# A change to a kernel

A Trainium2 kernel in Tile. Each change is traced through the code before it is run; then its result is given, and at the end why.

## The inputs

From the reference program:

~~~python
D_MODEL = 1024
BATCH = 1
SEQ = 256
DEPTH = 2
HEAD_DIM = 64
Q_BLOCK = 128
NSA_HEADS = 8
NSA_KV_HEADS = 2
CMP_LEN = 32
CMP_STRIDE = 16
CMP_HIDDEN = 256
SLC_LEN = 64
SLC_TOPN = 16
NSA_WINDOW = 512
FORCE_SCORE = 1e4
SB_HEADS = 4
SWA_HEADS = 4
SWA_KV_HEADS = 2
SWA_WINDOW = 128
NUM_BUCKETS = 32
MAX_DISTANCE = 128
N_BIAS_HEADS = NSA_HEADS + SWA_HEADS
D_FF = 2816
NORM_EPS = 1e-6
NEG_INF = -1e30
N_BRANCHES = 3
SPLIT_SIZES = (
    NSA_HEADS * HEAD_DIM,
    NSA_KV_HEADS * HEAD_DIM, NSA_KV_HEADS * HEAD_DIM,
    NSA_KV_HEADS * HEAD_DIM, NSA_KV_HEADS * HEAD_DIM,
    NSA_KV_HEADS * HEAD_DIM, NSA_KV_HEADS * HEAD_DIM,
    3 * NSA_HEADS,
    SB_HEADS * HEAD_DIM, SB_HEADS * HEAD_DIM, SB_HEADS * HEAD_DIM,
    SWA_HEADS * HEAD_DIM, SWA_KV_HEADS * HEAD_DIM, SWA_KV_HEADS * HEAD_DIM,
    N_BRANCHES * D_MODEL,
)
D_IN = sum(SPLIT_SIZES)
SPLIT_POINTS = tuple(int(p) for p in np.cumsum(SPLIT_SIZES)[:-1])
GRID_W = 64
CTX_LEN = 256
EPS = 1e-6
def setup_inputs(seed=0):
    out = dict(first_inputs(seed))
    for name, value in second_inputs(seed + 1).items():
        if name != "x":
            out[name + "_2"] = value
    return out
def setup_inputs(seed=0):
    import zlib
    import numpy as np
    out = dict(_drawn_inputs(seed))
    spreads = {}
    factors = {'ffn1_norm': 3.906,
     'mix_norm': 3.49,
     'nsa_q_norm': 8.0,
     'nsa_k_norm': 8.0,
     'swa_q_norm': 8.0,
     'swa_k_norm': 8.0,
     'swa_sinks': 62.592,
     'ffn2_norm': 4.733,
     'norm_mix_g_2': 4.305,
     'norm_mlp_g_2': 25.041,
     'hy_conv_b_2': 4.547,
     'attn_sink_2': 8.0,
     'final_g_2': 20.576,
     'ret_log_rate_2': 27.712,
     'od_w_in_2': 8.0,
     'od_w_out_2': 8.0}
    for name, (base, spread) in spreads.items():
        noise = np.random.default_rng([zlib.crc32(name.encode()), seed]).standard_normal(out[name].shape)
        drawn = base * np.exp(spread * noise) if base else spread * noise
        out[name] = jnp.asarray(drawn.astype(out[name].dtype))
    for name, factor in factors.items():
        out[name] = (out[name] * factor).astype(out[name].dtype)
    return out
~~~

## The kernel

This version passes the check below. Parts that the changes do not touch are left out, as marked.

~~~python
import math
from contextlib import ExitStack
import numpy as np
import concourse.bacc as bacc
import concourse.bass as bass
import concourse.tile as tile
from concourse import mybir
from concourse.bass_utils import run_bass_kernel_spmd
F32 = mybir.dt.float32
F32R = mybir.dt.float32r
AF = mybir.ActivationFunctionType
ALU = mybir.AluOpType
# ... lines 13 to 15 left out
D = 1024
S = 256
F1 = 2816
F2 = 4096
NEG = -1e30
EPS = 1e-6
L = 256
HALF = (slice(0, 64), slice(64, 128))
# ... lines 24 to 30 stand in the diff
FFN_MORE = dict(wraw=3, whi=1, wlo=1)
MIX_MORE = dict(whi=1, wlo=1)
def consts():
    c = {}
    p = np.arange(128)
    c["ident"] = np.eye(128, dtype=np.float32)
# ... lines 37 to 78 left out
    ang = ((np.float32(2.0 * math.pi) * tl).astype(np.float32) * bands[None, :]).astype(np.float32).astype(np.float64)
    c["hyz"] = np.ascontiguousarray(np.concatenate([tl, np.cos(ang), -np.sin(ang)], 1).astype(np.float32).T)
    c["hyt"] = np.ascontiguousarray(-tl.reshape(2, 128).T)
    return c
class Net:
    def __init__(self, ctx, nc, tc, a):
# ... lines 85 to 97 stand in the diff
        return t
    def load_const(self, name):
        src = self.a["c_" + name]
        t = self.const.tile(list(src.shape), F32, name="k_" + name)
        self.nc.gpsimd.dma_start(t, src)
        return t
    def setup(self):
# ... lines 105 to 111 stand in the diff
        nc.sync.dma_start(self.x[:, :, 0:512], xs[:, :, 0:512])
        self.ident = self.const.tile([128, 128], F32, name="k_ident")
        nc.scalar.dma_start(self.ident, a["c_ident"])
        v0 = self.act.tile([16, 128], F32, name="v0")
        nc.scalar.dma_start(v0, a["ffn1_norm"].rearrange("l (k d) -> (l k) d", d=128))
        nc.sync.dma_start(self.x[:, :, 512:1024], xs[:, :, 512:1024])
        ps = self.tp.tile([128, 16], F32, name="tp")
        nc.tensor.transpose(ps, v0, self.ident[:16, :16])
# ... lines 120 to 125 left out
    def setup_loads(self):
        nc, a = self.nc, self.a
        ld = nc.gpsimd.dma_start
        va = self.act.tile([128, 128], F32, name="junk", bufs=2)
# ... lines 130 to 146 left out
        vb = self.act.tile([128, 128], F32, name="junk", bufs=2)
# ... lines 148 to 160 left out
    def setup_rest(self):
        nc = self.nc
        va, vb = self.raw_rows
        ps = self.tp.tile([128, 2, 128], F32, name="tp")
        nc.tensor.transpose(ps[:, 0], va, self.ident)
        nc.tensor.transpose(ps[:, 1], vb, self.ident)
# ... lines 167 to 172 left out
    def background(self, steps, tiles=1, wait=0):
        self.fill, self.rate = steps, len(steps) / tiles
        self.credit = -wait * self.rate
    def tick(self):
        self.credit += self.rate
        while self.fill and self.credit >= 1.0:
            self.credit -= 1.0
            self.fill.pop(0)()
    def drain_fill(self):
        while self.fill:
            self.fill.pop(0)()
    def gain(self, name, l):
        if name == "ffn1_norm":
            return self.v0[:, 8 * l:8 * l + 8]
# ... lines 187 to 193 stand in the diff
        return pool.tile(shape, F32 if name == "wraw" else F32R, name=name, bufs=bufs)
    def more_weights(self, pool=None, **k):
        self.more_pool, self.more, self.turn = pool, k, {}
    def wload(self, src, k0, nk, c0, cn):
        nc = self.nc
        shape = [128, 2, 512] if cn > 256 else [128, 4, 256]
        raw = self.wtile("wraw", shape)
        hi = self.wtile("whi", shape)
        lo = self.wtile("wlo", shape)
        sl = (slice(None), slice(0, nk), slice(0, cn))
# ... lines 204 to 215 stand in the diff
        step = 2 if cn > 256 else 4
        return [(k0, min(step, nk - k0)) for k0 in range(0, nk, step)]
    def gemm(self, lhs, nk, src, c0, cn, nt, k_base=0, mid=None, done=None, skew=(False, False), turn=0):
        nc = self.nc
        out = [self.acc.tile([128, 512], F32, name="acc") for _ in range(nt)]
# ... lines 221 to 246 stand in the diff
                nc.tensor.matmul(o, h, wl, start=False, stop=False)
                nc.tensor.matmul(o, l, wh, start=False, stop=kt == end)
                if done and kt == end:
                    done(t, out[t])
            i += n
        return out
    def gemm_t(self, hT, nk, src, c0, cn, tok, skew=False, whole=False):
        nc = self.nc
        nt = tok.stop - tok.start
        per = 512 // nt
        banks = [self.acc.tile([128, per, nt], F32, name="acc") for _ in range(cn // 128 // per)]
        out = [banks[c // per][:, c % per] for c in range(cn // 128)]
# ... lines 259 to 265 stand in the diff
            part = []
            for k0, m in plan[i:i + n]:
                hi, lo = self.wload(src, k0, m, c0, cn)
                part += [(k0 + j, hi[:, j], lo[:, j]) for j in range(m)]
            last = i + n == len(plan)
# ... lines 271 to 277 stand in the diff
                order = [(k, c, slice(0, nt)) for k in part for c in cols]
            for (kt, wh, wl), c, q in order:
                cs = slice(c * 128, c * 128 + 128)
                ts = slice(tok.start + q.start, tok.start + q.stop)
                o = out[c][:, q]
                st, en = kt == 0 and q.start == 0 and c % per == 0, kt == nk - 1
                nc.tensor.matmul(o, wh[:, cs], xh[:, kt, ts], start=st, stop=False, skip_group_check=skew_or_pair)
                nc.tensor.matmul(o, wl[:, cs], xh[:, kt, ts], start=False, stop=False, skip_group_check=skew_or_pair)
                nc.tensor.matmul(o, wh[:, cs], xl[:, kt, ts], start=False, stop=en, skip_group_check=skew_or_pair)
            i += n
        return (out, banks) if whole else out
    def rstd(self, ss, n, inv_n, out=None):
        nc = self.nc
        ms = self.sm.tile([128, 32], F32, name="ms")
        nc.vector.tensor_scalar(ms[:, :n], ss, inv_n, EPS, op0=ALU.mult, op1=ALU.add)
        r = out if out is not None else self.sm.tile([128, 32], F32, name="rs")
        nc.gpsimd.tensor_tensor(r[:, :n], ms[:, :n], self.mhalf[:, :n], op=ALU.pow)
        return r
    def row_stats(self, x, ss, i, nt=2, c0=0, cn=512):
        nc = self.nc
        for t in range(nt):
            junk = self.act.tile([128, 512], F32, name="junk", bufs=2)
            nc.scalar.activation(junk[:, :cn], x[:, t, c0:c0 + cn], AF.Square, accum_out=ss[:, t, i:i + 1])
    def row_rstd(self, ss):
        nt = ss.shape[1]
        s2 = self.sm.tile([128, 4], F32, name="s2")
        self.nc.vector.tensor_reduce(s2[:, :nt], ss, axis=AX.X, op=ALU.add)
        return self.rstd(s2[:, :nt], nt, 1.0 / D)
    def split_T(self, x, h, w, hi, lo):
        nc = self.nc
        for kp in (2 * h, 2 * h + 1):
            ps = self.tp.tile([128, 2, 256], F32, name="tp")
            for j in range(2):
                for t in range(2):
                    kt = 2 * kp + j
                    nc.tensor.transpose(ps[:, j, t * 128:t * 128 + 128], x[:, t, kt * 128:kt * 128 + 128], self.ident)
            if w is None:
                ks = slice(2 * kp, 2 * kp + 2)
                nc.scalar.copy(hi[:, ks], ps)
                nc.vector.tensor_sub(lo[:, ks], ps, hi[:, ks].bitcast(F32))
                continue
            for j in range(2):
                kt = 2 * kp + j
                nc.scalar.activation(hi[:, kt], ps[:, j], AF.Copy, scale=w[:, kt:kt + 1])
                nc.vector.scalar_tensor_tensor(lo[:, kt], ps[:, j], w[:, kt:kt + 1], hi[:, kt].bitcast(F32),
                                               op0=ALU.mult, op1=ALU.subtract)
    def prep(self, x, w):
        h = self.hp.tile([128, 2, 8, 256], F32R, name="hA")
        hi, lo = h[:, 0], h[:, 1]
        ss = self.sm.tile([128, 2, 2], F32, name="ss")
        def piece(c0, cn):
            h = c0 // 512
            self.split_T(x, h, w, hi, lo)
            self.row_stats(x, ss, h, c0=h * 512)
        def finish():
# ... lines 333 to 371 stand in the diff
                f()
        return piece, finish
    def residual(self, x, lhs, nk, src, f, nxt=None, first=None):
        nc = self.nc
        for h in range(2):
            def done(t, acc):
                xs = x[:, t, h * 512:h * 512 + 512]
                nc.vector.scalar_tensor_tensor(xs, acc, f, xs, op0=ALU.mult, op1=ALU.add)
            self.gemm(lhs, nk, src, h * 512, 512, 2, done=done, mid=(lambda: nxt[0](0, 512)) if nxt and h == 1 else None if h else first)
        if nxt:
            nxt[0](512, 512)
    def ffn(self, x, pre, wg, wu, wd, nxt, hook):
        nc, tc = self.nc, self.tc
        lhs, r = pre[1]()
        with tc.tile_pool(name="ffn", bufs=2) as fp, tc.tile_pool(name="fa", bufs=1) as self.ffp:
# ... lines 387 to 389 left out
            def turn(c0, cn, t, av):
                nb = cn // 128
                ps = self.tp.tile([128, 4, 128], F32, name="tp")
                for b in range(nb):
                    nc.tensor.transpose(ps[:, b], av[:, b * 128:b * 128 + 128], self.ident)
                sl = (slice(None), slice(c0 // 128, c0 // 128 + nb), slice(t * 128, t * 128 + 128))
                nc.scalar.copy(ahi[sl], ps[:, :nb])
                nc.vector.tensor_sub(alo[sl], ps[:, :nb], ahi[sl].bitcast(F32))
            late = []
            def turn_late():
                while late:
                    turn(*late.pop(0))
            for c0 in range(0, F1, 512):
                cn = min(512, F1 - c0)
                g = self.gemm(lhs, 8, wg, c0, cn, 2, mid=turn_late)
                u = self.gemm(lhs, 8, wu, c0, cn, 2)
                for t in range(2):
                    sg = fp.tile([128, 512], F32, name="sg")
                    nc.scalar.activation(sg[:, :cn], g[t][:, :cn], AF.Silu, scale=r[:, t:t + 1])
# ... lines 409 to 411 left out
                    late.append((c0, cn, t, av))
# ... lines 413 to 420 left out
    def bias_strips(self):
# ... lines 422 to 424 left out
        with self.tc.tile_pool(name="bs", bufs=1) as bp:
# ... lines 426 to 429 left out
            rb = bp.tile([32, 12], F32, name="rb")
            nc.sync.dma_start(rb, a["rel_bias"])
            ps = self.tp.tile([128, 512], F32, name="tp")
            nc.tensor.matmul(ps[:12, :384], rb, oh, start=True, stop=True)
            row = bp.tile([12, 384], F32, name="brow")
# ... lines 435 to 443 left out
    def head_stats(self, mp, src, n, r):
        nc = self.nc
        ss = self.sm.tile([128, 2, 8], F32, name="hs")
        for t in range(2):
            sq = self.act.tile([128, 8, 64], F32, name="junk", bufs=2)
# ... lines 449 to 456 left out
        acc = self.gemm(lhs, 8, w, c0, cn, 2)
# ... lines 458 to 469 left out
            ps = self.tp.tile([128, 2, 256], F32, name="tp")
# ... lines 471 to 503 left out
        hi = self.hp.tile([128, 8, 512], F32R, name="hA")
        lo = self.hp.tile([128, 8, 512], F32R, name="hB")
# ... lines 506 to 508 left out
        A = self.act.tile([128, 2, 2, 128], F32, name="junk", bufs=2)
        ide = self.ident.rearrange("p (i two) -> p two i", two=2)
        for kv in range(2):
            ps = self.tp.tile([128, 2, 2, 64], F32, name="tp")
# ... lines 513 to 523 left out
        hp = self.tp.tile([128, 256], F32, name="tp")
# ... lines 525 to 527 left out
        def part(kv, q):
            raw = self.wtile("wraw", [128, 4, 256])
            w1 = a["nsa_cmp_%s_w1" % "kv"[kv]][l].rearrange("(j p) m -> p j m", p=128)
            nc.sync.dma_start(raw, w1[:, q * 4:q * 4 + 4])
            for jj in range(4):
                j = q * 4 + jj
                c = 32 * (2 * (j % 2) + kv)
                nc.tensor.matmul(hp[c:c + 32], B[:, j, kv].rearrange("p g n -> p (g n)"), raw[:, jj],
                                 start=j < 2, stop=j >= 14)
# ... lines 537 to 539 left out
            pt = self.tp.tile([128, 2, 2, 32], F32, name="tp")
# ... lines 541 to 546 left out
            po = self.tp.tile([32, 2, 64], F32, name="tp")
# ... lines 548 to 563 left out
            ps = self.tp.tile([128, 2, 16], F32, name="tp")
# ... lines 565 to 572 left out
            ps = self.tp.tile([128, 2, 128], F32, name="tp")
# ... lines 574 to 580 left out
    def put_split(self, hi, lo, src):
        self.nc.scalar.copy(hi, src)
        self.nc.vector.tensor_sub(lo, src, hi.bitcast(F32))
    def nsa(self, mp, t, g, qT, strip, sc, vs, vw, vc, gates, yhi, ylo):
        nc = self.nc
        nk = 128 * (t + 1)
        nb = t + 1
        tok = slice(t * 128, t * 128 + 128)
        S = mp.tile([128, 4, 2, nk], F32, name="big", bufs=4)
        if t == 0:
            ps = [self.tp.tile([128, 2, 2, 128], F32, name="tp") for _ in HALF]
# ... lines 592 to 600 left out
                ps = [self.tp.tile([128, 2, 256], F32, name="tp") for _ in HALF]
# ... lines 602 to 607 left out
        psc = self.tp.tile([128, 2, 32], F32, name="tp")
# ... lines 609 to 617 left out
        sm = self.sm.tile([128, 12], F32, name="sme")
# ... lines 619 to 637 left out
        per = 4 // (2 * nb)
        for h0 in range(0, 4, per):
            ps = self.tp.tile([128, per, 2 * nb, 128], F32, name="tp")
# ... lines 641 to 649 left out
        psc = self.tp.tile([32, 4, 128], F32, name="tp")
# ... lines 651 to 654 left out
        y = self.tp.tile([128, 2, 128], F32, name="tp")
# ... lines 656 to 667 left out
        pa = [self.tp.tile([128, 2, 256], F32, name="tp") for _ in HALF]
        pb = [self.tp.tile([128, 2, 128], F32, name="tp") for _ in HALF]
# ... lines 670 to 682 left out
        nc.scalar.activation(E, E, AF.Exp, scale=-1.0)
# ... lines 684 to 687 left out
            ps = self.tp.tile([128, 2, 256], F32, name="tp")
# ... lines 689 to 691 left out
        ps = self.tp.tile([128, 4, 128], F32, name="tp")
# ... lines 693 to 695 left out
        y = self.tp.tile([128, 2, 256], F32, name="tp")
# ... lines 697 to 706 left out
    def swa(self, mp, t, wqT, strip, wv, sink, yhi, ylo):
        nc = self.nc
        nb = t + 1
        nk = 128 * nb
        tok = slice(t * 128, t * 128 + 128)
        S = mp.tile([128, 4, nk], F32, name="big", bufs=4)
        ps = [self.tp.tile([128, 2, nk], F32, name="tp") for _ in HALF]
# ... lines 714 to 718 left out
        w = self.softmax_sink(S, [S[:, h] for h in range(4)], sink)
# ... lines 720 to 722 left out
        per = 4 // nb
        for h0 in range(0, 4, per):
            ps = self.tp.tile([128, per, nb, 128], F32, name="tp")
            for j in range(per):
                for kb in range(nb):
                    nc.tensor.transpose(ps[:, j, kb], S[:, h0 + j, kb * 128:kb * 128 + 128], self.ident)
            nc.scalar.copy(PT[:, :, h0:h0 + per].rearrange("p b h t -> p h b t"), ps)
        y = self.tp.tile([128, 2, 128], F32, name="tp")
# ... lines 731 to 735 left out
        self.put_split(yhi[:, 6:8, tok], ylo[:, 6:8, tok], y)
    def softmax_sink(self, S, rows, sink):
# ... lines 738 to 740 left out
        nc.vector.tensor_tensor(mx, mx, sink, op=ALU.max)
        nm = self.sm.tile([128, 4], F32, name="snm")
        nc.vector.tensor_scalar(nm, mx, -1.0, None, op0=ALU.mult)
        sm = self.sm.tile([128, 4], F32, name="ssm")
        for h, row in enumerate(rows):
            nc.scalar.activation(row, row, AF.Exp, bias=nm[:, h:h + 1], accum_out=sm[:, h:h + 1])
        es = self.sm.tile([128, 4], F32, name="ses")
        nc.vector.tensor_add(es, sink, nm)
# ... lines 749 to 753 left out
    def mixer(self, x, l, pre, nxt):
        nc, tc, a = self.nc, self.tc, self.a
        lhs, r = pre[1]()
        gain = lambda n: self.va[:, self.vrow[n] + l:self.vrow[n] + l + 1]
        w = a["w_in"][l]
# ... lines 759 to 765 stand in the diff
            kv1 = self.nat(mp, w, 512, 512, lhs, r, "kv1")
            kd = self.normed_k(mp, kv1[:, :, 256:384], "kd")
            self.key_tiles(kd, lambda g: self.KT[:, g, 0], gain("nsa_k_norm"))
            vc = []
            self.background(self.compress(mp, kv1, l, vc), 18)
            sqk = self.nat(mp, w, 1304, 512, lhs, r, "sqk")
            skT = mp.tile([128, 2, 256], F32, name="skT")
            for i in range(2):
                ps = self.tp.tile([128, 2, 256], F32, name="tp")
                for j in range(2):
                    for t in range(2):
                        nc.tensor.transpose(ps[:, j, t * 128:t * 128 + 128], sqk[:, t, i * 256 + j * 128:i * 256 + j * 128 + 128], self.ident)
                if i == 0:
                    nc.vector.tensor_copy(self.SQ, ps)
                else:
                    nc.scalar.activation(skT, ps, AF.Copy, scale=0.125)
# ... lines 782 to 788 left out
            for t in range(2):
                self.swa(mp, t, wqT, ws, wkv[:, :, 128:256], sink, yhi, ylo)
# ... lines 791 to 802 left out
            nc.scalar.activation(gates.rearrange("p t b h -> p t (b h)"), kv2[:, :, 256:280], AF.Tanh, scale=0.5)
# ... lines 804 to 810 left out
            def gate(b, h):
                acc = self.gemm(lhs, 8, w, 2584 + b * 1024 + h * 512, 512, 2)
# ... lines 813 to 819 left out
            def merge(b, h):
                src, k0, nk = ups[b]
                acc = self.gemm(lambda kt, t: (yhi[:, kt, t * 128:t * 128 + 128], ylo[:, kt, t * 128:t * 128 + 128]),
# ... lines 823 to 852 left out
        nc.scalar.activation(th, cv, AF.Tanh, scale=0.5)
# ... lines 854 to 858 left out
        for tok in range(2):
# ... lines 860 to 887 left out
            ps = self.tp.tile([128, 256], F32, name="tp")
# ... lines 889 to 901 left out
        raw = self.act.tile([96, 128], F32, name="modraw", bufs=1)
        bias = self.act.tile([128, 128], F32, name="junk", bufs=2)[:96]
# ... lines 904 to 909 left out
        ps = self.tp.tile([128, 96], F32, name="tp")
# ... lines 911 to 913 left out
        for kind, n in ((1, "norm_mix_g_2"), (4, "norm_mlp_g_2")):
# ... lines 915 to 923 left out
    def add_gated(self, xs, acc, gate):
        nc = self.nc
        tmp = self.act.tile([128, 512], F32, name="junk", bufs=2)[:, :acc.shape[1]]
        nc.vector.tensor_mul(tmp, acc, gate)
        nc.vector.tensor_add(xs, xs, tmp)
# ... lines 929 to 941 left out
    def hyena_filter(self):
# ... lines 943 to 945 left out
        with tc.tile_pool(name="hyf", bufs=1) as hp:
# ... lines 947 to 956 left out
                ps = self.tp.tile([64, 256], F32, name="tp")
# ... lines 958 to 970 left out
                    ps = self.tp.tile([128, 512], F32, name="tp")
# ... lines 972 to 979 left out
            ps = self.tp.tile([128, 4], F32, name="tp")
# ... lines 981 to 992 left out
            pr = self.tp.tile([1, 512], F32, name="tp")
# ... lines 994 to 1004 left out
                    ps = self.tp.tile([128, 512], F32, name="tp")
# ... lines 1006 to 1009 left out
    def even(self, x, ctx, hT, m, new_hT):
# ... lines 1011 to 1014 left out
        with tc.tile_pool(name="even", bufs=1) as ep:
# ... lines 1016 to 1033 left out
                t1 = self.act.tile([128, 8, 2, 16], F32, name="junk", bufs=2)[:, :nh]
                t2 = self.act.tile([128, 8, 2, 16], F32, name="junk", bufs=2)[:, :nh]
# ... lines 1036 to 1049 left out
                ps = self.tp.tile([128, 512], F32, name="tp")
# ... lines 1051 to 1055 left out
                ps = self.tp.tile([128, 512], F32, name="tp")
# ... lines 1057 to 1063 left out
                y = self.tp.tile([128, 4, 128], F32, name="tp")
# ... lines 1065 to 1068 left out
                    rows = [self.tp.tile([128, nk], F32, name="tp") for _ in HALF]
# ... lines 1070 to 1093 left out
                        ps = self.tp.tile([128, per, nb, 128], F32, name="tp")
# ... lines 1095 to 1129 left out
                ps = self.tp.tile([128, 512], F32, name="tp")
# ... lines 1131 to 1140 left out
            for s in range(2):
# ... lines 1142 to 1147 left out
                        ps = self.acc.tile([128, 512], F32, name="acc")
# ... lines 1149 to 1151 left out
                    t1 = self.act.tile([128, 512], F32, name="junk", bufs=2)
                    t2 = self.act.tile([128, 512], F32, name="junk", bufs=2)
# ... lines 1154 to 1159 left out
                for cp in range(2):
                    ps = self.tp.tile([128, 2, 256], F32, name="tp")
                    tmp = self.act.tile([128, 2, 256], F32, name="junk", bufs=2)
# ... lines 1163 to 1171 left out
                    sl = (slice(None), slice(2 * cp, 2 * cp + 2), slice(s * 256, s * 256 + 256))
                    self.put_split(yhi[sl], ylo[sl], tmp)
            gt = ep.tile([128, 2, D], F32, name="b8", bufs=5)
            ga = [self.mod_row(None, 0, tok, 2, gt[:, tok]) for tok in range(2)]
            ylhs = lambda kt, t: (yhi[:, kt, t * 128:t * 128 + 128], ylo[:, kt, t * 128:t * 128 + 128])
            pres = [self.prep_mod(ctx, m, 1, 3, self.b8T(ep)), self.prep_mod(x, m, 0, 3, self.b8T(ep))]
            return self.out_gated(x, ctx, ylhs, 8, a["ev_w_out_2"][0], ga, pres, new_hT, turn=4)
# ... lines 1179 to 1181 left out
    def out_gated(self, x, ctx, lhs, nk, src, rows, pres=None, new_hT=None, after=None, turn=0):
        nt = 4 if ctx is not None else 2
        hT = None
        end = SPLIT[nt] if pres or after else [512]
        for c0, cn in zip([0] + [1024 - sum(end[i:]) for i in range(len(end))], [512] + end):
            last = c0 + cn == D and pres
            if last:
                hT = new_hT()
            def mid():
                for p in pres:
                    p[0](0, 512)
            def done(t, acc):
                if nt == 2:
# ... lines 1195 to 1212 stand in the diff
        w1, w2 = a["mlp_w1_2"][i], a["mlp_w2_2"][i]
        nt = 4 if ctx is not None else 2
        ntok = 128 * nt
        toks = slice(0, 512) if ctx is not None else slice(256, 512)
        nchunk = 4
        with tc.tile_pool(name="mlp", bufs=1) as mp:
            if ctx is not None:
                self.ffp = mp
                def bufs():
                    t = [mp.tile([128, 2, 1024], F32, name="xA%d" % j) for j in range(2)]
# ... lines 1223 to 1233 stand in the diff
                    for i, acc in enumerate(banks):
                        c = slice(i * n, i * n + n)
                        rl = mp.tile([128, n, ntok], F32, name="rl", bufs=2)
                        nc.scalar.activation(rl, acc, AF.Relu)
# ... lines 1238 to 1244 stand in the diff
                pres = make_pres(mp) if last and make_pres else None
                hT2 = self.out_gated(x, ctx, lhs, nchunk * 4, w2[r0:r0 + nchunk * 512], rows, pres, new_hT, after if last else None)
        return hT2
    def odd(self, x, hT, m, new_hT):
        nc, tc, a = self.nc, self.tc, self.a
        w = a["od_w_in_2"][0]
        xh, xl = hT
        lhs = lambda kt, t: (xh[:, kt, t * 128:t * 128 + 128], xl[:, kt, t * 128:t * 128 + 128])
        lat = lambda kt, t: lhs(kt, t + 2)
        with tc.tile_pool(name="odd", bufs=1) as op:
            yhi = op.tile([128, 16, 256], F32R, name="yhi")
            ylo = op.tile([128, 16, 256], F32R, name="ylo")
# ... lines 1257 to 1263 stand in the diff
                Vh = op.tile([128, 4, 512], F32R, name="Vh")
                Vl = op.tile([128, 4, 512], F32R, name="Vl")
                acc = self.gemm(lhs, 8, w, 2048 + h * 512, 512, 4, skew=(h == 0, False))
                for t in range(4):
                    self.put_split(Vh[:, t], Vl[:, t], acc[t])
                return Vh, Vl
            def turned(bufs, pool_name, n, r, tok0, dst):
                cos, sin = tabs[:, 2 * r, tok0:tok0 + n], tabs[:, 2 * r + 1, tok0:tok0 + n]
                t1 = self.act.tile([128, 512], F32, name="junk", bufs=2)[:, :n]
                t2 = self.act.tile([128, 512], F32, name="junk", bufs=2)[:, :n]
# ... lines 1274 to 1279 left out
            for h in range(4):
                Vh, Vl = vproj(h)
                ka = self.gemm_t(hT, 8, w, 1024 + h * 256, 256, slice(0, 512))
                kr = []
                for r in range(2):
                    k = op.tile([128, 2, 512], F32, name="kr", bufs=2)
                    turned(ka, "k", 512, r, 0, k)
                    kr.append(k)
                qa = self.gemm_t(hT, 8, w, h * 256, 256, slice(256, 512))
                qr = []
                for r in range(2):
                    q = op.tile([128, 2, 256], F32, name="qr", bufs=2)
                    turned(qa, "q", 256, r, 256, q)
                    qr.append(q)
                sts = []
                for r in range(2):
                    st = op.tile([128, 512], F32, name="strip", bufs=2)
                    nc.scalar.activation(st, dexp[:, r], AF.Exp, scale=lg[:, r * 4 + h:r * 4 + h + 1])
# ... lines 1298 to 1300 left out
                    plan = ((0, 256, 0, 2), (1, 128, 0, 2), (2, 0, 0, 2), (3, 0, 1, 1)) if r == 0 else \
                           ((0, 128, 0, 2), (1, 0, 0, 2), (3, 256, 0, 2), (2, 384, 0, 1))
                    sh = op.tile([128, 4, 256], F32R, name="sh", bufs=2)
                    sl = op.tile([128, 4, 256], F32R, name="sl", bufs=2)
                    for pi in range(2):
                        ps = self.tp.tile([128, 2, 256], F32, name="tp")
                        for j in range(2):
                            kt, c0, t0, tn = plan[2 * pi + j]
# ... lines 1309 to 1311 left out
                            tmp = self.act.tile([128, 512], F32, name="junk", bufs=2)[:, :tn * 128]
                            nc.vector.tensor_mul(tmp, ps[:, j, :tn * 128], st[:, c0:c0 + tn * 128])
                            ts = slice(t0 * 128, (t0 + tn) * 128)
                            self.put_split(sh[:, kt, ts], sl[:, kt, ts], tmp)
                    sts.append((sh, sl, plan))
                ys = []
                for r in range(2):
                    g = self.gemm(lat, 8, w, 4096 + r * 2048 + h * 512, 512, 2)
                    sh, sl, plan = sts[r]
                    for t in range(2):
                        sg = op.tile([128, 512], F32, name="sg", bufs=4)
                        nc.scalar.activation(sg, g[t], AF.Tanh, scale=0.5)
                        nc.vector.scalar_tensor_tensor(sg, sg, 1.0, g[t], op0=ALU.add, op1=ALU.mult)
                        o = self.tp.tile([128, 512], F32, name="tp")
                        kts = [kt for kt, c0, t0, tn in plan if t0 <= t < t0 + tn]
                        for n, kt in enumerate(kts):
                            ts = slice(t * 128, t * 128 + 128)
                            nc.tensor.matmul(o, sh[:, kt, ts], Vh[:, kt], start=n == 0, stop=False)
                            nc.tensor.matmul(o, sh[:, kt, ts], Vl[:, kt], start=False, stop=False)
                            nc.tensor.matmul(o, sl[:, kt, ts], Vh[:, kt], start=False, stop=n == len(kts) - 1)
                        ss = self.sm.tile([128, 32], F32, name="oss")
                        junk = self.act.tile([128, 512], F32, name="junk", bufs=2)
                        nc.scalar.activation(junk, o, AF.Square, accum_out=ss[:, 0:1])
                        rr = self.rstd(ss[:, 0:1], 1, 1.0 / 512)
                        nc.vector.scalar_tensor_tensor(sg, o, rr[:, 0:1], sg, op0=ALU.mult, op1=ALU.mult)
                        ys.append(sg)
                for t in range(2):
                    y = ys[t]
                    nc.vector.tensor_add(y, y, ys[2 + t])
                    ps = self.tp.tile([128, 4, 128], F32, name="tp")
                    for b in range(4):
                        nc.tensor.transpose(ps[:, b], y[:, b * 128:b * 128 + 128], self.ident)
                    sl = (slice(None), slice(4 * h, 4 * h + 4), slice(t * 128, t * 128 + 128))
                    self.put_split(yhi[sl], ylo[sl], ps)
            gk = op.tile([128, D], F32, name="kr", bufs=2)
            ga = self.mod_row(None, 1, 0, 2, gk)
# ... lines 1348 to 1355 stand in the diff
        with tc.tile_pool(name="h2", bufs=1) as hp:
            ctx = hp.tile([128, 2, D], F32, name="ctx")
            nc.scalar.dma_start(ctx, a["ctx_2"].rearrange("b (t p) d -> p (b t) d", p=128))
            hT = self.even(x, ctx, hT, m0, new_hT)
            m1 = []
            def pres(pool):
                self.drain_fill()
                r = []
                for t, tok in ((ctx, 1), (x, 0)):
                    xA = pool.tile([128, 8, 256], F32, name="xA%d" % tok)
                    r.append(self.prep_mod(t, m1[0], tok, 0, xA))
                return r
            hT = self.mlp(x, ctx, hT, 0, pres, new_hT, m1=m1)
            hT = self.odd(x, hT, m1[0], new_hT)
            fg = self.load_to(hp, a["final_g_2"].rearrange("(o d) -> o d", o=1).to_broadcast([128, D]), [128, D], "ctx", eng=nc.gpsimd)
            ss = self.sm.tile([128, 2, 4], F32, name="fss", bufs=1)
            nc.vector.memset(ss, 0.0)
            o = out.rearrange("b (t p) d -> p (b t) d", p=128)
            y = self.hp.tile([128, 2, D], F32, name="hA")
            def after(t, c0, cn):
                self.row_stats(x[:, t:t + 1], ss[:, t:t + 1], c0 // 256, 1, c0, cn)
                c = slice(c0, c0 + cn)
                nc.vector.tensor_mul(y[:, t, c], x[:, t, c], fg[:, c])
                if c0 + cn == D:
                    r = self.row_rstd(ss[:, t:t + 1])
                    for j in range(2):
                        c = slice(j * 512, j * 512 + 512)
                        if not j:
                            (nc.vector if t else nc.gpsimd).tensor_scalar(y[:, t, c], y[:, t, c], r[:, 0:1], None, op0=ALU.mult)
                        else:
                            nc.scalar.activation(y[:, t, c], y[:, t, c], AF.Copy, scale=r[:, 0:1])
                        (nc.scalar if j else nc.sync).dma_start(o[:, t, c], y[:, t, c])
            self.mlp(x, None, hT, 1, after=after)
def body(nc, tc, a, out, stage=None):
    with ExitStack() as ctx:
        net = Net(ctx, nc, tc, a)
        x = net.x
        net.hp = ctx.enter_context(tc.tile_pool(name="hp", bufs=1))
        with tc.tile_pool(name="b1", bufs=1) as net.b1:
            pre = net.prep(x, net.gain("ffn1_norm", 0))
# ... lines 1396 to 1400 left out
            for l in range(2):
# ... lines 1402 to 1410 left out
                pre = net.ffn(x, pre, a["ffn1_w_gate"][l], a["ffn1_w_up"][l], a["ffn1_w_down"][l],
                              lambda: net.prep(x, net.gain("mix_norm", l)), hook1)
                pre = net.mixer(x, l, pre, lambda: net.prep(x, net.gain("ffn2_norm", l)))
                with tc.tile_pool(name="pre", bufs=1) as pp:
                    st = {}
                    def hook2(chunk):
                        if chunk:
                            return
                        if l == 0:
                            g = net.hyena_filter()
                            steps, ada = [lambda: next(g, None)] * HY, net.ada(0, range(2, 4), bufs)
                            for i, f in enumerate(ada):
                                steps.insert(W2 + 2 * i, f)
                            net.background(steps, T2)
                            return
                        c = pp.tile([128, 2, D], F32, name="ctx")
                        nc.scalar.dma_start(c, a["ctx_2"].rearrange("b (t p) d -> p (b t) d", p=128))
                        st["m0"] = net.mod_columns(0)
                        st["ctx"] = piece, finish = net.prep_mod(c, st["m0"], 1, 0, pp.tile([128, 8, 256], F32, name="xA1"))
                        net.background([lambda: piece(0, 512), lambda: piece(512, 512)] + net.ada(1, range(2), bufs), T3, W3)
                    def nxt():
                        if l == 0:
                            return net.prep(x, net.gain("ffn1_norm", 1))
                        st["hT"] = net.new_hT()
                        net.background(net.fill + st["ctx"][1](*st["hT"], 0, run=False), 8)
                        return net.prep_mod(x, st["m0"], 0, 0, pp.tile([128, 8, 256], F32, name="xA0"))
                    pre = net.ffn(x, pre, a["ffn2_w_gate"][l], a["ffn2_w_up"][l], a["ffn2_w_down"][l], nxt, hook2)
                    if l:
# ... lines 1439 to 1445 stand in the diff
        arrays["in_%s_dram" % name] = v
        args[name] = nc.dram_tensor("in_%s_dram" % name, v.shape, mybir.dt.from_np(v.dtype), kind="ExternalInput").ap()
    out = nc.dram_tensor("out_0_dram", (1, S, D), F32, kind="ExternalOutput").ap()
    with tile.TileContext(nc) as tc:
        body(nc, tc, args, out)
    r = run_bass_kernel_spmd(nc, [arrays], core_ids=[0])
    return r.results[0]["out_0_dram"]
~~~

## The check

Each version is built for the chip and then run in the instruction-level simulator with its race detector on. The run must end, and the outputs must be finite and agree with the reference within bounds. A version can fail by a data race, a semaphore race, a deadlock, NaN or inf, wrong values, a read of memory that it has not written, or a refusal by the build. The simulator fills memory that was never written with NaN and refuses most reads of bytes that still belong to an earlier tile. Tile gives a tile its slot at its first write; tiles of one tag take their slots in the order in which the code first writes them, while other ready work may be reordered; a deadlock over slots is found when the kernel is built.

## Change 1, to the kernel above

~~~diff
--- before.py
+++ after.py
@@ -24,7 +24,6 @@
 NAT = 5
 HY, W2 = 14, 4
 CB = 4
-ENG = {2: [0, 1], 4: [0, 1, 1]}
 T1, T2, T3, T4 = 46, 54, 28, 36
 W1, W3, W4 = 0, 4, 8
 SPLIT = {2: [512], 4: [512]}
@@ -85,13 +84,18 @@
         self.nc, self.tc, self.a, self.ctx = nc, tc, a, ctx
         pool = lambda n, b, **k: ctx.enter_context(tc.tile_pool(name=n, bufs=b, **k))
         self.const = pool("const", 1)
+        self.gap(pool, "gap0", 16)
         self.wp = pool("wp", 3)
         self.act = pool("act", 1)
         self.sm = pool("sm", 4)
+        self.gap(pool, "gap1", 56)
         self.acc = pool("acc", 4, space=PS)
         self.tp = pool("tp", 4, space=PS)
         self.dram = pool("dram", 1, space=DRAM)
         self.setup()
+    def gap(self, pool, name, n):
+        t = pool(name, 1).tile([128, n], F32, name=name)
+        self.nc.gpsimd.memset(t, 0.0)
     def load_to(self, pool, src, shape, name, eng=None, **k):
         t = pool.tile(shape, F32, name=name, **k)
         (eng or self.nc.sync).dma_start(t, src)
@@ -105,7 +109,6 @@
         nc, a = self.nc, self.a
         self.background([])
         self.loads = 0
-        self.eng = []
         self.more_weights()
         self.x = self.act.tile([128, 2, D], F32, name="x")
         xs = a["x"].rearrange("b (t p) d -> p (b t) d", p=128)
@@ -187,7 +190,7 @@
         r = self.vrow[name] + 8 * l
         return self.va[:, r:r + 8]
     def wtile(self, name, shape):
-        own = {"wraw": 4, "whi": 3, "wlo": 3}[name]
+        own = 4
         more = self.more.get(name, 0)
         i = self.turn[name] = (self.turn.get(name, -1) + 1) % (own + more)
         pool, bufs = (self.wp, own) if i < own else (self.more_pool, more)
@@ -204,12 +207,8 @@
         nc.sync.dma_start(raw[sl], src[k0 * 128:(k0 + nk) * 128, c0:c0 + cn].rearrange("(k p) n -> p k n", p=128))
         self.loads += 1
         with self.tc.high_priority(120 if self.loads <= 2 else 0):
-            e = self.eng.pop(0) if self.eng else 0
-            if e & 2:
-                nc.gpsimd.tensor_copy(hi[sl], raw[sl])
-            else:
-                nc.scalar.copy(hi[sl], raw[sl])
-            (nc.gpsimd if e & 1 else nc.vector).tensor_sub(lo[sl], raw[sl], hi[sl].bitcast(F32))
+            nc.scalar.copy(hi[sl], raw[sl])
+            nc.vector.tensor_sub(lo[sl], raw[sl], hi[sl].bitcast(F32))
         self.tick()
         return hi, lo
     def tiles(self, src, nk, c0, cn):
@@ -221,26 +220,28 @@
         plan = self.tiles(src, nk, c0, cn)
         plan = [p for p in plan if p[0] >= turn] + [p for p in plan if p[0] < turn]
         first, end = plan[0][0], sum(plan[-1]) - 1
-        group = 2 if cn > 256 else 1
-        i = 0
+        group = 4 if cn > 256 else 2
+        i = done_k = 0
+        wait = 6 if skew[1] and len(plan) == group else min(4, nk - 2) * nt
         while i < len(plan):
-            if mid and i == min(2, len(plan) - 1):
-                mid()
             n = 1
-            if nt == 4 and i == 0 and skew[0] or skew[1] and i == len(plan) - group:
+            if i == 0 and skew[0] or skew[1] and i == len(plan) - group:
                 n = group
             part = []
             for k0, m in plan[i:i + n]:
                 hi, lo = self.wload(src, k0, m, c0, cn)
                 part += [(k0 + j, hi[:, j, :cn], lo[:, j, :cn]) for j in range(m)]
             last = i + n == len(plan)
-            if i == 0 and skew[0] and nt == 4:
-                order = [(k, t) for ts in ((0, 1), (2, 3)) for k in part for t in ts]
+            if i == 0 and skew[0]:
+                order = [(k, t) for ts in (((0, 1), (2, 3)) if nt == 4 else ((0,), (1,))) for k in part for t in ts]
             elif last:
                 order = [(k, t) for t in range(nt) for k in part]
             else:
                 order = [(k, t) for k in part for t in range(nt)]
             for (kt, wh, wl), t in order:
+                if mid and done_k == wait:
+                    mid()
+                done_k += 1
                 h, l = lhs(kt + k_base, t)
                 o = out[t][:, :cn]
                 nc.tensor.matmul(o, h, wh, start=kt == first, stop=False)
@@ -259,7 +260,7 @@
         skew_or_pair = skew or per > 1
         xh, xl = hT
         plan = self.tiles(src, nk, c0, cn)
-        group = 2 if cn > 256 else 1
+        group = 4 if cn > 256 else 2
         i = 0
         while i < len(plan):
             n = group if i == 0 and skew else 1
@@ -271,7 +272,8 @@
             cols = range(cn // 128)
             if i == 0 and skew:
                 hf = nt // 2
-                order = [(k, c, slice(q * hf, q * hf + hf)) for q in range(2) for k in part for c in cols]
+                order = [(k, c, slice(q * hf, q * hf + hf)) for q in range(2)
+                         for ks in [part[j:j + 2] for j in range(0, len(part), 2)] for c in cols for k in ks]
             elif last:
                 order = [(k, c, slice(0, nt)) for c in cols for k in part]
             else:
@@ -333,39 +335,41 @@
             lhs = lambda kt, t: (hi[:, kt, t * 128:t * 128 + 128], lo[:, kt, t * 128:t * 128 + 128])
             return lhs, self.row_rstd(ss)
         return piece, finish
-    def prep_mod(self, x, m, tok, kind, xA):
-        nc = self.nc
-        ss = self.sm.tile([128, 2, 4], F32, name="ssm")
+    def prep_mod(self, x, m, tok, kind, xA, nt=2):
+        nc = self.nc
+        n = 128 * nt
+        ss = self.sm.tile([128, nt, 4], F32, name="ssm")
         seen = []
         def piece(c0, cn):
             k0 = c0 // 128
-            ps = [self.tp.tile([128, 2, 256], F32, name="tp") for _ in range(cn // 256)]
-            for t in range(2):
+            per = 4 // nt
+            ps = [self.tp.tile([128, per, n], F32, name="tp") for _ in range(cn // 128 // per)]
+            for t in range(nt):
                 for i in range(cn // 128):
-                    nc.tensor.transpose(ps[i // 2][:, i % 2, t * 128:t * 128 + 128], x[:, t, (k0 + i) * 128:(k0 + i) * 128 + 128], self.ident)
+                    nc.tensor.transpose(ps[i // per][:, i % per, t * 128:t * 128 + 128], x[:, t, (k0 + i) * 128:(k0 + i) * 128 + 128], self.ident)
             for i in range(cn // 128):
-                nc.scalar.activation(xA[:, k0 + i], ps[i // 2][:, i % 2], AF.Copy, scale=m[:, tok, kind + 1, k0 + i:k0 + i + 1])
-            self.row_stats(x, ss, len(seen), c0=c0, cn=cn)
+                nc.scalar.activation(xA[:, k0 + i], ps[i // per][:, i % per], AF.Copy, scale=m[:, tok, kind + 1, k0 + i:k0 + i + 1])
+            self.row_stats(x, ss, len(seen), nt, c0=c0, cn=cn)
             seen.append(c0)
-        rb = self.act.tile([128, 1, 256], F32, name="rb", bufs=2)
+        rb = self.act.tile([128, 1, n], F32, name="rb", bufs=2)
         def scales():
             r = self.row_rstd(ss[:, :, :len(seen)])
-            dg = self.act.tile([128, 2, 128], F32, name="junk", bufs=2)
-            ps = self.tp.tile([128, 2, 128], F32, name="tp")
-            for t in range(2):
+            dg = self.act.tile([128, nt, 128], F32, name="junk", bufs=2)
+            ps = self.tp.tile([128, nt, 128], F32, name="tp")
+            for t in range(nt):
                 nc.vector.tensor_scalar(dg[:, t], self.ident, r[:, t:t + 1], None, op0=ALU.mult)
                 nc.tensor.matmul(ps[:, t], self.ones, dg[:, t], start=True, stop=True)
             nc.scalar.copy(rb[:, 0], ps.rearrange("p t k -> p (t k)"))
         def part(hi, lo, cols, kp):
             ks = slice(2 * kp, 2 * kp + 2)
-            nc.vector.tensor_mul(xA[:, ks], xA[:, ks], rb.to_broadcast([128, 2, 256]))
+            nc.vector.tensor_mul(xA[:, ks], xA[:, ks], rb.to_broadcast([128, 2, n]))
             for kt in (2 * kp, 2 * kp + 1):
                 sh = m[:, tok, kind, kt:kt + 1]
                 nc.scalar.activation(hi[:, kt, cols], xA[:, kt], AF.Identity, bias=sh)
                 nc.vector.scalar_tensor_tensor(lo[:, kt, cols], xA[:, kt], sh, hi[:, kt, cols].bitcast(F32),
                                                op0=ALU.add, op1=ALU.subtract)
         def finish(hi, lo, col0, run=True):
-            steps = [scales] + [lambda kp=kp: part(hi, lo, slice(col0, col0 + 256), kp) for kp in range(4)]
+            steps = [scales] + [lambda kp=kp: part(hi, lo, slice(col0, col0 + n), kp) for kp in range(4)]
             if not run:
                 return steps
             for f in steps:
@@ -759,7 +763,7 @@
         with tc.tile_pool(name="mix", bufs=1) as mp:
             self.more_weights(mp, **MIX_MORE)
             M = self.mixer_tiles()
-            sink = mp.tile([128, 4], F32, name="sink")
+            sink = mp.tile([128, 64], F32, name="sink")[:, 0:4]
             nc.sync.dma_start(sink, a["swa_sinks"][l:l + 1].to_broadcast([128, 4]))
             yhi = mp.tile([128, 8, 256], F32R, name="yhi")
             ylo = mp.tile([128, 8, 256], F32R, name="ylo")
@@ -1195,18 +1199,17 @@
                     xs, row = x[:, t], rows[0]
                 else:
                     xs, row = (ctx[:, t], rows[1]) if t < 2 else (x[:, t - 2], rows[0])
-                self.add_gated(xs[:, c0:c0 + cn], acc[:, :cn], row[:, c0:c0 + cn])
+                with self.tc.high_priority(400 if last else 0):
+                    self.add_gated(xs[:, c0:c0 + cn], acc[:, :cn], row[:, c0:c0 + cn])
                 if after:
                     after(t, c0, cn)
-                if pres and c0 and t % 2:
-                    p = pres[t // 2]
+                if pres and c0 and (nt == 2 or t % 2):
+                    p = pres[t if nt == 2 else t // 2]
                     p[0](c0, cn)
                     if last:
-                        p[1](*hT, 256 if nt == 2 else 256 * (t // 2))
+                        p[1](*hT, 256 + 128 * t if nt == 2 else 256 * (t // 2))
             self.gemm(lhs, nk, src, c0, cn, nt, mid=mid if c0 == 512 and pres else None, done=done,
                       skew=(False, bool(last or after and c0)), turn=0 if c0 else turn)
-        if pres:
-            self.eng = list(ENG[nt])
         return hT
     def mlp(self, x, ctx, hT, i, make_pres=None, new_hT=None, after=None, m1=None):
         nc, tc, a = self.nc, self.tc, self.a
@@ -1223,11 +1226,30 @@
                     return [t[j // 2][:, j % 2] for j in range(4)]
                 self.background(self.ada(1, range(2, 6), bufs) + [lambda: None, lambda: m1.append(self.mod_columns(1))], T4, W4)
             rows = [self.mod_row(mp, i, tok, 5, "gm%d" % tok) for tok in range(2 if ctx is not None else 1)]
+            turns = []
             for part in range(F2 // 512 // nchunk):
                 parts = []
                 for ch in range(nchunk):
                     hi = mp.tile([128, 4, ntok], F32R, name="ahi", bufs=nchunk)
                     lo = mp.tile([128, 4, ntok], F32R, name="alo", bufs=nchunk)
+                    parts.append((hi, lo))
+                    if ctx is None and part == 0 and ch == 0:
+                        xlhs = lambda kt, t: tuple(h[:, kt, 256 + t * 128:384 + t * 128] for h in hT)
+                        acc = self.gemm(xlhs, 8, w1, 0, 512, nt, skew=(True, False))
+                        for t in range(nt):
+                            sq = mp.tile([128, 2, 256], F32, name="sq", bufs=2)
+                            rl = mp.tile([128, 2, 256], F32, name="rl", bufs=2)
+                            flat = lambda v: v.rearrange("p a n -> p (a n)")
+                            nc.scalar.activation(flat(rl), acc[t], AF.Relu)
+                            nc.vector.tensor_mul(sq, rl, rl)
+                            def turn(t=t, sq=sq, hi=hi, lo=lo):
+                                ps = self.tp.tile([128, 4, 128], F32, name="tp")
+                                for c in range(4):
+                                    nc.tensor.transpose(ps[:, c], sq[:, c // 2, c % 2 * 128:c % 2 * 128 + 128], self.ident)
+                                ts = slice(t * 128, t * 128 + 128)
+                                self.put_split(hi[:, :, ts], lo[:, :, ts], ps)
+                            turns.append(turn)
+                        continue
                     banks = self.gemm_t(hT, 8, w1, (part * nchunk + ch) * 512, 512, toks,
                                         skew=ctx is not None and part == 0 and ch == 0, whole=True)[1]
                     n = 4 // len(banks)
@@ -1238,7 +1260,8 @@
                         sq = mp.tile([128, n, ntok], F32, name="sq", bufs=2)
                         nc.vector.tensor_mul(sq, rl, rl)
                         self.put_split(hi[:, c], lo[:, c], sq)
-                    parts.append((hi, lo))
+                    while turns:
+                        turns.pop(0)()
                 lhs = lambda kt, t: tuple(p[:, kt % 4, t * 128:t * 128 + 128] for p in parts[kt // 4])
                 r0 = part * nchunk * 512
                 last = part == F2 // 512 // nchunk - 1
@@ -1257,7 +1280,8 @@
             tabs = self.load_to(op, a["c_rope1"], [128, 4, 512], "rope1")
             dexp = self.load_to(op, a["c_decay"], [128, 2, 512], "dexp")
             dmask = self.load_to(op, a["c_dmask"], [128, 2, 128], "dmaskc")
-            lg = self.load_to(op, a["ret_log_rate_2"].rearrange("l r h -> l (r h)").to_broadcast([128, 8]), [128, 8], "lg")
+            lg = op.tile([128, 64], F32, name="lg")[:, 0:8]
+            nc.sync.dma_start(lg, a["ret_log_rate_2"].rearrange("l r h -> l (r h)").to_broadcast([128, 8]))
             nc.scalar.activation(lg, lg, AF.Exp)
             nc.vector.tensor_scalar(lg, lg, -1.0, None, op0=ALU.mult)
             def vproj(h):
@@ -1348,8 +1372,8 @@
             nc.vector.tensor_scalar(ga, ga, 0.5, None, op0=ALU.mult)
             ylhs = lambda kt, t: (yhi[:, kt, t * 128:t * 128 + 128], ylo[:, kt, t * 128:t * 128 + 128])
             xA = op.tile([128, 8, 256], F32, name="Vh")
-            pre = self.prep_mod(x, m, 0, 3, xA)
-            return self.out_gated(x, None, ylhs, 16, a["od_w_out_2"][0], [ga], [pre], new_hT)
+            pres = [self.prep_mod(x[:, t:t + 1], m, 0, 3, xA[:, :, t * 128:t * 128 + 128], 1) for t in range(2)]
+            return self.out_gated(x, None, ylhs, 16, a["od_w_out_2"][0], [ga], pres, new_hT)
     def second(self, x, hT, m0, out):
         nc, tc, a = self.nc, self.tc, self.a
         new_hT = self.new_hT
@@ -1439,7 +1463,7 @@
                         pre[1](*st["hT"], 256)
         net.second(x, st["hT"], st["m0"], out)
 def kernel(**inputs):
-    nc = bacc.Bacc("TRN2", target_bir_lowering=False, num_devices=1)
+    nc = bacc.Bacc("TRN2", target_bir_lowering=False, num_devices=1, dynamic_dma_scratch_size=8192)
     arrays, args = {}, {}
     for name, v in list(inputs.items()) + [("c_" + n, v) for n, v in consts().items()]:
         v = np.ascontiguousarray(v)
~~~

### Trace

Step 1. The hunks in order.
- `ENG` and `self.eng` go; `wload` always uses ScalarE for hi and VectorE for lo.
- `gap0` (64 B) and `gap1` (224 B) pools appear, each with a GpSimd memset.
- `wtile`: `own` becomes 4 for `whi` and `wlo`.
- `gemm`: group 4 or 2, skew at nt=2, `mid` by step count.
- `gemm_t`: group 4 or 2, new skewed order.
- `prep_mod`: parameter `nt`; tags `ssm`, `rb`, `junk`, `tp`.
- `sink` and `lg` become slices of [128, 64] tiles.
- `out_gated`: priority, one `pres` per token tile at nt=2.
- `mlp`: chunk 0 is computed naturally and transposed later; tags `sq`, `rl`, `ahi`, `alo`.
- `odd`: two preps over halves of `xA`.
- `dynamic_dma_scratch_size=8192`.

Step 2. Space. A `whi` slot is 2*512*4 = 4096 B, so the two extra slots cost 8192 B. The scratch falls from the 16 KiB that the Trainium skill gives on its SBUF page to 8 KiB, which returns 8192 B. The gaps add 288 B at all times; `sink` grows from 16 to 256 B and `lg` from 32 to 256 B in their own pools. The peak total cannot be formed because many tiles are left out. Whether 8 KiB of descriptor ring suffices for the GpSimd DMAs is likewise not decidable here. Growth is small, and some risk stays.

Step 3. Does a group of four find slots? At cn=512 and nk=8, the plan is (0,2),(2,2),(4,2),(6,2), and `n = group` loads all four before any matmul. Each of `wraw`, `whi`, `wlo` has four `wp` slots. With `MIX_MORE`, the rotation for `whi` is five long, so four consecutive tiles use at most four `wp` slots and one extra. At cn=256 the plan is (0,4),(4,4) with group 2. The old three slots would not have held four; `own = 4` closes it. Fill steps inside `tick` can take a `wraw`, as `part` in `compress` does, but each `wraw` that `wload` takes is freed by its two conversions rather than by the group's matmuls.

Step 4. `gemm` flags. For skew at nt=2, order is t=0 with k 0..7, then t=1 with k 0..7; `start=kt == first` and the stop at `kt == end` occur once per bank. For `turn=4` the plan is 4,6,0,2, giving first=4 and end=3. With nk=16 and skew[1], i goes 0,1,2,3, then n=4 at i=4 takes k 8..15; t=0 finishes before t=1. Each output has its own `acc` tile, so no start clears another's bits.

Step 5. Does `mid` fire once, early enough? In `even`, nk=8, nt=4, group equals the plan: wait=6, which is inside t=0 before `done(0)`. In `odd`, nk=16, nt=2: wait=8, after k 0..3; `done(0)` is at step 24 (16 steps for k 0..7, then 8 more). In `ffn`, nk=8: wait=8 of 16, also when cn=256 at the last chunk. So `piece(0, 512)` precedes `piece(512, 512)` and `seen` is [0, 512]. The printed residual has nk=22 from F1, and `mid` there runs at kt=4. What `first` is in `ffn` is left out; if it is the last chunk's late turn (k 20, 21), it precedes their readers.

Step 6. `gemm_t` skew. It is used with 512 tokens, per=1, one bank per c. For q=0 the order is k 0,1 over c 0..3, then 2,3, and so on; q=1 follows. `st` holds only at kt=0, q=0 and clears the bits of the 2 KiB bank. At q=1, kt=0 the start is False; columns 256..511 have clear bits and are overwritten. Now the q=0 half reaches stop before the q=1 half begins. Does that trip a check? `skip_group_check=skew_or_pair` is true, and the Trainium skill's PSUM page says last_mm has no observable effect. Sums over k stay complete.

Step 7. `prep_mod` at nt=1. n=128, per=4, `ps` is one [128, 4, 128] tile of exactly 2 KiB. `x[:, t:t+1]` is indexed with t=0. `ss` is [128, 1, 4]; the reduce gives one column. `dg` and `ps` are [128, 1, 128]; `rb` is [128, 1, 128], broadcast to [128, 2, 128] against `xA[:, ks]`, also [128, 2, 128]. At nt=2, per=2 and n=256 restore the old shapes. In `even` and `second` nt stays 2 while `out_gated` has four tiles, so `pres[t // 2]` is right.

Step 8. Columns of hT in `odd`. finish for t=0 writes 256:384, for t=1 384:512. Columns 0:256 stay unwritten. Readers: `xlhs` takes 256+128t : 384+128t, and `gemm_t` uses `toks = slice(256, 512)`. No unwritten column is read. `xA` under tag `Vh` is 8*256*4 = 8192 B, equal to `Vh`; its halves are disjoint in columns.

Step 9. Chunk 0 in `mlp`. `acc[t]` is [128 tokens, 512 features]; `flat(rl)` matches. Block c is `sq[:, c // 2, c % 2 * 128...]`, transposed into `ps[:, c]`, then copied to `hi[:, :, ts]` of [128, 4, 128]. That is the layout `gemm_t` gives for features c*128. Both tiles are turned after chunk 1, before the w2 gemm reads `parts[0]`.

Step 10. Is there a slot cycle on `sq`? It has bufs=2; chunk 0 holds both slots until its transposes, which stand in the code after chunk 1's `tensor_mul(sq, rl, rl)`. Chunk 1's `sq` therefore needs a turn's transposes first. Those need chunk 0's `sq`, `ident` and a `tp` slot; no earlier unwritten `tp` tile depends on chunk 1's `sq`, and four slots exist. They are ready PE work and may pass the blocked multiply.

Step 11. Does `ahi` close the cycle? Chunk 1's `hi` is first written before chunk 0's, so a turn's `put_split` must follow chunk 1's first write. The transposes into two `tp` slots do not need `ahi`; they release both `sq` slots, chunk 1 proceeds, then the copies run. Four `ahi` slots hold all four chunks. The chain is acyclic, provided ready transposes can be hoisted, as the check's stated rule allows.

Step 12. Engines and small edits. Transposes go to PSUM in F32; in the lines that this change adds, GpSimd only memsets SBUF gaps. `add_gated` at raised priority keeps its data dependencies, and `junk` tiles are still first written in code order; `dg` is freed by its PE matmul. `sink` and `lg` are filled by DMA over exactly the columns read. No printed line still reads `self.eng` or `ENG`.

Step 13. Weighing. No printed line gives wrong sums, an unwritten read or a surplus slot holder. The riskiest access is the first write of chunk 1's `sq`; it is closed by the transposes in `turn`, which depend on neither `ahi` nor the new `sq`. After that come the space total and the smaller scratch, which remain uncounted. The forecast is that the version passes.

Verdict before the run: it passes the check (chance of passing: 77 in 100).

### Result

The version passed the check. It also gave the right result on a Trainium2 chip.

## Why change 1 passed

A near version read memory that it had not written, or went out of bounds:

~~~text
RuntimeError: Attempt to read data for sbuf tensor b8_12294 (id: 1858) accessed memory that's potentially conflicting with
  - b8_11877 (line 1019, 
~~~

From that version to this one:

~~~diff
--- before.py
+++ after.py
@@ -223,4 +223,5 @@
         group = 4 if cn > 256 else 2
         i = done_k = 0
+        wait = 6 if skew[1] and len(plan) == group else min(4, nk - 2) * nt
         while i < len(plan):
             n = 1
@@ -239,5 +240,5 @@
                 order = [(k, t) for k in part for t in range(nt)]
             for (kt, wh, wl), t in order:
-                if mid and done_k == min(4, nk - 2) * nt:
+                if mid and done_k == wait:
                     mid()
                 done_k += 1
~~~

The easiest place to break is the `gemm` in `even`'s `out_gated` for columns 512 to 1023: nk=8, nt=4, `skew=(False, True)`. Its plan has four tiles, equal to `group`, so one group holds all k and the order is t by t. `done(0)` follows step index 7 and `done(1)` index 15. `done(1)` calls `p[0](512, 512)` and `p[1]`, whose `part` multiplies all eight k tiles of `xA`.

The near version tests `done_k == min(4, nk - 2) * nt`, which is 16. So `mid`, which issues `piece(0, 512)`, comes after `done(1)`. The first prep's `part` then reads `xA[:, 0:4]` before any write, and `scales` sees one entry in `seen`. That fits the refused read of `b8_12294` over bytes of `b8_11877`; the tensor is likely the `xA` from `self.b8T(ep)`, whose body is left out.

Here `wait = 6 if skew[1] and len(plan) == group` runs `mid` inside t=0, before either `done`. With nk=16 the plan has eight tiles and the other branch holds: `mid` at 8 against `done(0)` at index 23 for nt=2, and at 16 against index 39 for nt=4. The rule comes from the code's issue order and the message: a tile's bytes must be written before `part` reads them.

The trace in hindsight. Step 5 decided it: wait=6 in `even` falls before `done(0)`, so `piece(0, 512)` precedes `piece(512, 512)`. It did not work out the other value, 16 against index 15, which is the failure the near version shows, and step 13 ranked the first write of chunk 1's `sq` as riskier. The pass settles the open doubts of step 2 (space and the 8192-byte scratch, here also run on the chip) and the hoisting assumed in steps 10 and 11. Step 2 rested on left-out tiles, and part of step 5 on the left-out `first` in `ffn`.

To carry over. When a loop order changes from k by k to output by output, recompute at which step each callback placed by a step count fires, against the first completion callback that uses its results, for every nk and nt that reaches the loop.
